# A change to a kernel

A Trainium2 kernel in raw Bass. Each change is traced through the code before it is run; then its result is given, and at the end why.

## The inputs

From the reference program:

~~~python
D_MODEL = 1024
BATCH = 1
SEQ = 512
DEPTH = 1
SB_HEADS = 8
SB_HEAD_DIM = 64
SB_WIDTH = SB_HEADS * SB_HEAD_DIM
MLA_HEADS = 8
MLA_NOPE_DIM = 64
MLA_ROPE_DIM = 32
MLA_V_DIM = 64
MLA_Q_RANK = 384
MLA_KV_RANK = 256
MLA_WIDTH = MLA_HEADS * MLA_V_DIM
MLA_QK_DIM = MLA_NOPE_DIM + MLA_ROPE_DIM
Q_BLOCK = 128
ROPE_BASE = 10000.0
EPS = 1e-6
SPLITS = (SB_WIDTH, SB_WIDTH, SB_WIDTH, SB_WIDTH,
          MLA_Q_RANK, MLA_KV_RANK, MLA_ROPE_DIM, MLA_WIDTH,
          D_MODEL, D_MODEL)
IN_WIDTH = int(sum(SPLITS))
SPLIT_POINTS = tuple(int(v) for v in np.cumsum(SPLITS)[:-1])
PLE_DIM = 256
MIX_WIDTH = D_MODEL
GDN_WIDTH = D_MODEL // 2
GDN_HEAD_DIM = 128
GDN_HEADS = GDN_WIDTH // GDN_HEAD_DIM
FOX_WIDTH = MIX_WIDTH - GDN_WIDTH
FOX_HEAD_DIM = 64
FOX_HEADS = FOX_WIDTH // FOX_HEAD_DIM
CONV_WIDTH = 4
CHUNK = 64
D_FF = -(-8 * D_MODEL // (3 * 256)) * 256
IN_SIZES = [3 * GDN_WIDTH, GDN_WIDTH, GDN_HEADS, GDN_HEADS, 3 * FOX_WIDTH, FOX_HEADS]
def setup_inputs(seed=0):
    out = dict(first_inputs(seed))
    for name, value in second_inputs(seed + 1).items():
        if name != "x":
            out[name + "_2"] = value
    return out
def setup_inputs(seed=0):
    import zlib
    import numpy as np
    out = dict(_drawn_inputs(seed))
    spreads = {}
    factors = {'b_ada': 7.882,
     'norm_gain': 8.0,
     'q_norm_gain': 8.0,
     'w_uq': 5.191,
     'kv_norm_gain': 8.0,
     'ple_norm_w_2': 3.625}
    for name, (base, spread) in spreads.items():
        noise = np.random.default_rng([zlib.crc32(name.encode()), seed]).standard_normal(out[name].shape)
        drawn = base * np.exp(spread * noise) if base else spread * noise
        out[name] = __import__('jax').numpy.asarray(drawn.astype(out[name].dtype))
    for name, factor in factors.items():
        out[name] = (out[name] * factor).astype(out[name].dtype)
    return out
~~~

## The kernel

This version passes the check below. Parts that the changes do not touch are left out, as marked.

~~~python
import math
from contextlib import ExitStack
import concourse.bass as bass
import numpy as np
from concourse import mybir
F32 = mybir.dt.float32
F32R = mybir.dt.float32r
I32 = mybir.dt.int32
BF16 = mybir.dt.bfloat16
ALU = mybir.AluOpType
ACT = mybir.ActivationFunctionType
AX = mybir.AxisListType
S = 512
# ... lines 14 to 17 left out
FFB = 22
EXPLN = "natural_log_exp_and_others"
SILU = "silu_and_others"
O_IDENT, O_NIDENT, O_ONES, O_NONES, O_TRI, O_COL = 0, 128, 256, 384, 512, 640
# ... lines 22 to 31 left out
RIGHT = {1: 0, 5: 1, 7: 2, 2: 3, 3: 4, 4: 5, 6: 6}
QUARTER = 128 * 4 * 128
RUN = FFB * QUARTER // 128
# ... lines 35 to 54 left out
PRODUCTS = products()
AT = {k: i for i, k in enumerate(PRODUCTS)}
# ... lines 57 to 77 left out
    def __init__(self, sem, keys, step=1):
        self.sem = sem
# ... lines 80 to 84 left out
        self.sem, self.n = sem, 0
# ... lines 86 to 91 left out
    def wait_ge(self, sem, value):
        if self.met.get(id(sem), 0) < value:
            self.met[id(sem)] = value
            self.eng.wait_ge(sem, value)
# ... lines 96 to 114 left out
HALVES = (0, 1)
# ... lines 116 to 157 left out
def build(nc, w_all, cst_d, rc_d, gc_d, rm_d, vec_d, x_d, xn_d, c_d, pos_d, ada_d, p_d, ln_d, out_d):
# ... lines 159 to 170 left out
    with top:
        def sem(n):
            return top.enter_context(nc.semaphore(n))
        def sig(n, keys=(0,), step=1):
            return Sig(sem(n), keys, step)
        def sb(stack, name, shape, dt=F32):
            return stack.enter_context(nc.sbuf_tensor(name, shape, dt))
        PB = [top.enter_context(nc.psum_tensor(f"pb{i}", [128, 512], F32)) for i in range(8)]
# ... lines 179 to 191 left out
        sq = sb(top, "sq", [128, 2, S])
        ssq = sb(top, "ssq", [128, S])
        rsb = sb(top, "rsb", [128, S])
        tmpf = sb(top, "tmpf", [128, 2, S])
        ple = nc.dram_tensor("ple_scratch", (8, 128, S), F32, kind="Internal").ap()
        sums = nc.dram_tensor("w_sums", (4, 128 * RUN), F32, kind="Internal").ap()
# ... lines 198 to 208 left out
        junk2 = rsb[:, :].bitcast(BF16)
# ... lines 210 to 236 left out
        with ExitStack() as s5:
            mhi = sb(s5, "mhi", [128, NB, S], F32R)
            mlo = sb(s5, "mlo", [128, NB, S], F32R)
            ssq2 = sb(s5, "ssq2", [128, S])
# ... lines 241 to 276 left out
        NM, X = fk, fv
        with ExitStack() as hs:
            hlo3 = sb(hs, "hlo3", [128, NB, S], F32R)
        k2.close()
        with ExitStack() as fw:
            xq4 = sb(fw, "xq4", [128, 4, 3, 256])
            sb(fw, "pad5", [128, 26112])
            xqs = sb(fw, "xqs", [128, 2, 6, 256])
# ... lines 285 to 292 stand in the diff
        with ExitStack() as fd:
            hhi4 = sb(fd, "hhi4", [128, NB, S], F32R)
            hlo4 = sb(fd, "hlo4", [128, NB, S], F32R)
            opBh, opBl, opCh, opCl = (sb(fd, n, [128, FK, 256], F32R) for n in ("opBh", "opBl", "opCh", "opCl"))
            xt0, xt1, xt2 = (sb(fd, f"xt{t_}", [128, D]) for t_ in range(3))
        with ExitStack() as fs:
            sb(fs, "pad8", [128, 43, 256])
# ... lines 300 to 316 left out
        nat = rsb[:, :].rearrange("p (a b) -> p a b", a=4)
        fP5, fPT5 = (x[:, :, :].rearrange("p a b -> p (a b)").rearrange("p (a b) -> p a b", b=S) for x in (fP, fPT))
        l2sq = [sq[:, 0, :], sq[:, 1, :], cbt2[:, 0, :], cbt2[:, 1, :]] + [fP5[:, k, :] for k in range(4)]
        l2rt = [tmpf[:, 0, :], tmpf[:, 1, :]] + [fPT5[:, k, :] for k in range(5)] + [fP5[:, 4, :]]
        EG = [fP5[:, h, :] for h in range(4)]
        SD = [sq[:, 0, :], sq[:, 1, :], cbt2[:, 0, :], cbt2[:, 1, :]]
        KD = [tmpf[:, 0, :], tmpf[:, 1, :], fPT5[:, 0, :], fPT5[:, 1, :]]
# ... lines 324 to 326 left out
        pp_, sg_ = tmpf, ssq
        squares = [ssq[:, :]] + [x[:, i, :] for x, i in ((sq, 0), (sq, 1), (sq, 0), (sq, 1), (tmpf, 0), (tmpf, 1), (sq, 0))]
        U, W = X, NM
# ... lines 330 to 334 left out
        p5d, hg = sq, sq
        dump = [x[:, :].bitcast(BF16)[:, 512 * k:512 * k + 512] for x in (ssq, rsb) for k in range(2)]
        s5 = (bcst[:, :, :].rearrange("p a b -> p (a b)").bitcast(F32), cst[:, O_NONES:O_NONES + 256])
# ... lines 338 to 363 left out
        def weights_of(name, idx):
# ... lines 365 to 367 left out
            hi, lo = (x.rearrange("p (k n) -> p k n", k=kb) for x in split_at(w, kb * n))
            return hi, lo, w
# ... lines 370 to 384 left out
        def quarter(kind, q, u):
            at = QOFF + (q * FFB + u) * QUARTER
            src = sums[q, u * QUARTER:(u + 1) * QUARTER] if kind == "sum" else w_all[at:at + QUARTER]
# ... lines 388 to 410 left out
        def inverse(pr, p0=0, p1=128):
            return X[p0:p1, pr, :].rearrange("p (a b) -> p a b", a=8)
        def turned(pr, p0=0, p1=128):
            return X[p0:p1, 2 + pr, :].rearrange("p (a b) -> p a b", a=8)
# ... lines 415 to 434 left out
        PROD = sig("pe_prod", PRODUCTS)
# ... lines 436 to 448 left out
        RSQ = sig("act_rsqrt", [(k, s_) for k in ("x", "cq", "kv", "r1", "n12", *range(8), "ffn", "ple2", "ple0", "fin2", "fin0", "fin1")
                                for s_ in ("ln", "exp")])
# ... lines 451 to 459 left out
        NRM = sig("pe_nrm", ("cq", "kv", "r1", "n12", *range(8), "ffn", "columns", *(("x", i) for i in range(8)),
# ... lines 461 to 480 left out
        TXR = sig("dve_txr", [(r, m) for r in "ow" for m in range(8)])
        G12, ALX, ROW1, LG1, LG2, ROW2 = (
            sig(n) for n in ("dve_g12", "act_al", "dve_row1", "dve_lg1", "act_lg2", "dve_row2"))
        FQK, TX1B, ROWT = sig("dve_fqk", range(8)), sig("dve_tx1b", range(8)), sig("pe_rowt")
        NAT, COL1, COLS, FV = sig("dve_nat"), sig("dve_col1"), sig("act_cols"), sig("act_fv", (0, 1))
        CZERO, CVE, GQ = sig("pool_czero"), sig("dve_cve", range(12)), sig("dve_gq", range(12))
        FV2, CBM, CB = sig("dve_fv2", (3, 2)), sig("pe_cb", range(8)), sig("cb_read", range(8))
        GQS, GZ, GZS = sig("act_gqs", range(12)), sig("dve_gz", range(4)), sig("act_gzs", range(4))
# ... lines 489 to 506 stand in the diff
        OPH, OPL = sig("act_op", PARTS), sig("dve_op", PARTS)
        H4H, H4L = sig("act_h4", range(8)), sig("dve_h4", range(8))
        PGT, FIN = sig("act_pgt", range(len(UNITS))), sig("dve_fin", ("first", (2, 0), (2, 1), (3, 0), (3, 1), "gain0", "gain1", 0, (1, 1)))
        DTAIL = sig("dve_tail", [(k, i) for i in range(len(UNITS)) for k in ("m", "x")])
        ROOTS = [(2, "sums"), (0, "sums"), (2, "sum"), (3, "sum"), (0, "sum"), (1, "all")]
        RF = sig("dve_rf", ROOTS)
# ... lines 513 to 523 left out
        def used(w):
            name, idx = PLAN[w][:2]
            if name == "st":
                return PROD(PRODUCTS[2 * idx + 1])
# ... lines 528 to 532 left out
        def sync_program(e):
            S_ = Queue(e)
            loaded = [0]
            def load(upto):
                while loaded[0] < min(upto, len(PLAN)):
                    i = loaded[0]
                    if i == len(PLAN) - 1:
                        S_.wait_ge(*FV_(("late", 1)))
# ... lines 541 to 601 left out
        def pool_program(e):
# ... lines 603 to 617 left out
            for step_ in (2048.0, 1.0):
                G.wait_ge(*GPS.tick())
                e.tensor_scalar(rn[:, :], ang[:, :], 1 / (2 * math.pi * step_), 12582912.0, ALU.mult, ALU.add
# ... lines 621 to 623 left out
                for pt in parts:
# ... lines 625 to 627 left out
                    e.tensor_tensor(ang[:, :], ang[:, :], rk[:, :], ALU.add).then_inc(GPS.sem, 1)
# ... lines 629 to 633 left out
            e.tensor_tensor(krs[64:96, :], tmpf[64:96, 0, :], tmpf[64:96, 1, :], ALU.add).then_inc(ROPED.sem, 1)
            done = [0]
            def sum_step(out, src, add, run=RUN):
                for c in range(0, run, 2048):
# ... lines 638 to 641 left out
                    if add:
                        e.dma_start(o, i, accum_op=ALU.add).then_inc(SUMS[n % 3].sem, 16)
# ... lines 644 to 657 left out
            G.wait_ge(*RSQ(("n12", "exp")))
# ... lines 659 to 689 left out
        def tensor_program(e):
            T = Queue(e)
            free = [[] for _ in range(8)]
            def mm(out, lhs, rhs, start, stop):
                return e.matmul(out, lhs, rhs, start=start, stop=stop, skip_group_check=True)
# ... lines 695 to 697 left out
            def mm3(out, lh, ll, rh, rl, start, stop):
                mm(out, lh, rl, start, False)
                mm(out, ll, rh, False, False)
                return mm(out, lh, rh, False, stop)
            def project(name, idx, m, b, act, q=0, n0=0, k0=0, start=True, stop=True, mark=None):
                hi, lo, w = weights_of(name, idx)
# ... lines 704 to 708 left out
                for k in range(kn):
                    T.wait_ge(*LO(key(k0 + k)))
# ... lines 711 to 715 left out
            def project_group(chs, act, order=range(8), split=True, between=None, alone=0):
                ah, al, key = act
                order = list(order)
                def high(name, idx, m, b, k):
                    hi, lo, w = weights_of(name, idx)
# ... lines 721 to 729 left out
                def low(name, idx, m, b, k):
                    hi, lo, w = weights_of(name, idx)
# ... lines 732 to 751 left out
            def project_nat(name, banks, act, between=None):
                ah, al, key = act
                for c in range(4):
                    if c == 2 and between is not None:
                        between()
                    hi, lo, w = weights_of(name, c)
# ... lines 758 to 789 left out
            for m in range(8):
                f, t_ = m // 4, m % 4
                hi, lo, w = weights_of("pp", f)
# ... lines 793 to 904 left out
            hi, lo, w = weights_of("uv", 0)
# ... lines 906 to 1185 left out
            for pr in PAIRS:
                T.wait_ge(*VD(("x", 5, pr)))
                bank(4 * pr)
                for j in range(8):
                    t = mm(PB[4 * pr][64:128, 64 * j:64 * j + 64], beside(NM, pr)[:, j, :], inverse(pr, 0, 64)[:, j, :], True, True)
# ... lines 1191 to 1193 left out
            for pr in PAIRS:
# ... lines 1195 to 1197 left out
                for j in range(8):
                    t = mm(PB[4 * pr + 2][0:64, 64 * j:64 * j + 64], prod(pr, 64, 128)[:, j, :], diag(Y, pr, 1)[:, j, :], True, True)
                t.then_inc(PD.sem, 1)
                free[4 * pr + 2] = [AD(("y", 6, pr))]
            def inv_u(t_):
                b = GB["u", t_]
                bank(b)
                for h in range(4):
                    t = mm(PB[b][:, 128 * h:128 * h + 128], hh(Y, h, t_), hh(VBN, h, t_), True, True)
# ... lines 1207 to 1216 left out
            def chunk_state(c):
                bank(2 + c % 2)
                for h in range(4):
                    t = mm(PB[2 + c % 2][:, 128 * h:128 * h + 128], hh(KDEC, h, c), news(c)[:, 128 * h:128 * h + 128],
# ... lines 1221 to 1223 left out
            def chunk_out(c):
                for h in range(4):
                    t = mm(PB[4 + c % 2][:, 128 * h:128 * h + 128], hh(QKT, h, c), news(c)[:, 128 * h:128 * h + 128],
# ... lines 1227 to 1247 left out
            for c in range(1, 4):
# ... lines 1249 to 1251 left out
                for h in range(4):
                    t = mm(PB[c % 2][:, 128 * h:128 * h + 128], hh(W, h, c), st2[:, c % 2, 128 * h:128 * h + 128], True, True)
# ... lines 1254 to 1256 left out
                for h in range(4):
                    mm(PB[4 + c % 2][:, 128 * h:128 * h + 128], hh(gq, h, c), st2[:, c % 2, 128 * h:128 * h + 128], h == 0, False)
# ... lines 1259 to 1268 left out
            for m in range(8):
                if m > 3:
                    project("wo2", m, 128, m, oact)
                free[m] = [TXR(("w", m))]
            def product(p_, u):
                hi, lo, w = weights_of("st", AT[p_, u] // 2)
                k0, x = 4 * (AT[p_, u] % 2), RIGHT[p_]
                b = FF_BANK[p_] + 4 * (u % 2)
                T.wait_ge(*WLO(w))
                if p_ in (1, 5):
                    bank(b)
                elif p_ in (6, 2):
# ... lines 1281 to 1300 stand in the diff
                    t = mm(PB[6][:, t_:t_ + 1], rsb[:, 128 * t_:128 * t_ + 128], ident[:, 0:1], True, True)
                t.then_inc(NRM.sem, 1)
                free[6] = [FV_(("columns", 0))]
            def turn_in(i):
                t_, f = BLOCKS[i]
                bank(TURN_BANK[i % 2])
                for k in range(4):
                    t = e.transpose(PB[TURN_BANK[i % 2]][:, 128 * k:128 * k + 128], hh(xT, 4 * f + k, t_), ident)
                t.then_inc(NRM.sem, 1)
                free[TURN_BANK[i % 2]] = [FA(("x_in", i))]
            def turn_back(i):
                b = BACK_BANK[i % 4]
                bank(b)
                T.wait_ge(*FV_(("x_d", i)))
# ... lines 1315 to 1318 left out
            for s_, (p_, j) in enumerate(DOWN):
                n = DOWN_P.index(p_)
                hi, lo, w = weights_of("dn", s_ // 2)
# ... lines 1322 to 1329 left out
                if j == 0:
                    if p_ == 6:
                        T.wait_ge(*FA(("seed_d", 1)))
                    if p_ in (7, 3):
                        T.wait_ge(*FV_(("third", 1)))
                    if p_ == 4:
                        T.wait_ge(*FV_(("late", 1)))
                for tb in range(2):
# ... lines 1338 to 1341 left out
                    t = mm3(PB[b][:, :], oph[n % 3][:, j, c], opl[n % 3][:, j, c], hi[:, s_ % 2, :], lo[:, s_ % 2, :],
                            j == 0 and p_ in (1, 5), j == FK - 1)
                t.then_inc(DONE.sem, 1)
                if (p_, j) == (5, FK - 1):
                    free[2], free[6] = [FA(("p5_d", 0))], [FA(("p5_d", 1))]
                if (p_, j) == (2, FK - 1):
                    free[0], free[4] = [FV_(("x_d", 0))], [FV_(("x_d", 1))]
            for b, i in ((3, 4), (7, 5), (1, 6), (5, 7)):
                free[b] = [FV_(("x_d", i))]
            for i, (f, t_, c0, wd) in enumerate(UNITS):
# ... lines 1352 to 1355 left out
                for j in range(4):
                    hi, lo, w = weights_of("pg", 4 * f + j)
                    T.wait_ge(*WLO(w))
                    for q in range(2):
                        k = 2 * j + q
                        T.wait_ge(*H4L(max(BLOCKS.index((t_, x)) for x in range(k // 4 + 1))))
                        t = mm3(PB[b][:, 0:wd], hh(hhi4, k, t_), hh(hlo4, k, t_), hi[:, q, c0:c0 + wd], lo[:, q, c0:c0 + wd],
# ... lines 1363 to 1367 left out
        def scalar_program(e):
            A = Queue(e)
            split_to = [0]
            def copy(out, in_, **kw):
                return e.activation(out, in_, ACT.Copy, **kw)
            def conv(name, idx=0, look=LOOK):
                while split_to[0] < min(PIDX[name, idx] + 1 + look, len(PLAN)):
# ... lines 1375 to 1380 left out
                    hi = split_at(w, n)[0]
                    if PLAN[i][0] == "pg":
                        for q in range(2):
                            c, k = slice(512 * q, 512 * q + 512), 2 * (PLAN[i][1] % 4) + q
                            t = copy(hi[:, c], raw_of(i)[:, c], scale=vc(V_PN + k))
                        t.then_inc(WHI.sem, 1)
                    else:
                        copy(hi, raw[:, i % NRAW, 0:n]).then_inc(WHI.sem, 1)
            def root(dst, b, n, key, bias=eps_c, scale=0.0):
                A.wait_ge(*NRM(key))
                e.activation(dst, PB[b][:, :], ACT.Ln, bias=bias, scale=1.0 / n).then_inc(RSQ.sem, 1)
                A.wait_ge(*RSQ((key, "ln")))
                e.activation(dst, dst, ACT.Exp, scale=-0.5, bias=scale).then_inc(RSQ.sem, 1)
# ... lines 1394 to 1397 left out
            def x_square(t_):
                A.wait_ge(*XIN[t_]())
                e.activation((sq, tmpf)[t_ // 2][:, :, :].rearrange("p a b -> p (a b)"), xn[:, t_, :], ACT.Square,
                             accum_out=rsx[:, t_:t_ + 1]).then_inc(XSQ.sem, 1)
            def modulated(b):
# ... lines 1403 to 1406 left out
                for out, sem_ in ((hhi[:, b, :], HI1.sem), (tmpf[:, b % 2, :], HI.sem)):
# ... lines 1408 to 1413 left out
            for m in range(8):
# ... lines 1415 to 1421 left out
                if m == 5:
# ... lines 1423 to 1425 left out
                    e.activation(rsx[:, :], rsx[:, :], ACT.Ln, bias=eps_c, scale=1.0 / D).then_inc(RSQ.sem, 1)
                    A.wait_ge(*RSQ(("x", "ln")))
                    e.activation(rsx[:, :], rsx[:, :], ACT.Exp, scale=-0.5).then_inc(RSQ.sem, 1)
# ... lines 1429 to 1530 left out
            def rotary_rows(r):
                A.wait_ge(*KCB(("sum", r)))
                for i in range(4):
                    copy(qc[64:96, 4 * r + i, :], (sq, tmpf)[r][32 * i:32 * i + 32, 1, :]).then_inc(QC.sem, 1)
# ... lines 1535 to 1633 left out
            for m in range(8):
                if m > 1:
                    conv("wo", m)
                A.wait_ge(*TXR(("o", m)))
# ... lines 1638 to 1641 left out
                e.activation(sq[:, 1, :] if m else ssq[:, :], xT[:, m, :], ACT.Square).then_inc(SQ.sem, 1)
                if m > 1:
                    A.wait_ge(*SS(("o", 2 * m - 1)))
                e.activation(sq[:, 0, :] if m else ssq2[:, :], xT[:, m, :], ACT.Square, scale=vc(V_N1 + m)
                             ).then_inc(SQ.sem, 1)
            conv("small")
            root(rsb[:, :], 6, D, "r1")
# ... lines 1649 to 1740 left out
            for t_ in range(4):
                A.wait_ge(*PD(("ro", t_)))
                for h in range(4):
                    c = slice(128 * h, 128 * h + 128)
                    t = e.activation(sq[:, t_ % 2, c], PB[4 + t_ % 2][:, c], ACT.Square, accum_out=rso[:, t_, h:h + 1])
# ... lines 1746 to 1753 left out
            def scaled(m):
                A.wait_ge(*TXR(("w", m)))
                if m > 5:
                    A.wait_ge(*LO(("w", m - 2)))
                copy(xq4[:, m, 0:3:2, :] if m < 4 else xqs[:, m % 2, 0:2, :], xT[:, m, :].rearrange("p (a b) -> p a b", a=2),
                     scale=vc(V_FN + m)).then_inc(FA.sem, 1)
            def square_in(m):
                A.wait_ge(*TXR(("w", m)))
# ... lines 1762 to 1764 left out
            def combined_high(m):
                A.wait_ge(*FV_(("x", m)))
                if m < 4:
                    copy(xhi[:, m, 0:2, :], xq4[:, m, 0:2, :]).then_inc(HI.sem, 1)
                else:
                    copy(xhi[:, m - 4, 2:7, :], xqs[:, m % 2, 1:6, :]).then_inc(HI.sem, 1)
            for m in range(7):
                conv("wo2", 0, m + 4)
                scaled(m)
                square_in(m)
                combined_high(m)
            scaled(7)
            square_in(7)
            def seed(u):
# ... lines 1779 to 1789 stand in the diff
            def act_high(u):
                A.wait_ge(*FV_(("a", u)))
                copy(opAh[:, u, :], act_of(u, 0, 1, 256)[:, 0, :], scale=-1.0).then_inc(HI.sem, 1)
            def conv_for(p_, u):
                conv("st", AT[p_, u] // 2)
# ... lines 1795 to 1806 stand in the diff
            act_high(0)
            for u in range(2, FFB):
# ... lines 1809 to 1818 stand in the diff
            silu(FFB - 1)
            def part_high(n, i):
                if n in SUMMED:
                    A.wait_ge(*L2N((n, i)))
                    src = part(ops, n, i)
                else:
                    A.wait_ge(*FV_(("sums", FFB - 1)))
                    A.wait_ge(*(PROD(PRODUCTS[-1]) if n == 2 else DONE((DOWN_P[n - 3], FK - 1))))
                    src = side({2: "AD", 4: "D", 5: "DB", 6: "CD"}[n], i)
                copy(part(oph, n, i), src).then_inc(OPH.sem, 1)
            def down_seed(tb):
                A.wait_ge(*DONE((1, FK - 1)))
                A.wait_ge(*FV_(("a", FFB - 1)))
                copy(PB[DOWN_BANK[6][tb]][:, :], PB[DOWN_BANK[1][tb]][:, :]).then_inc(FA.sem, 1)
            def down_fifth(tb):
                A.wait_ge(*DONE((5, FK - 1)))
                copy(p5d[:, tb, :], PB[DOWN_BANK[5][tb]][:, :]).then_inc(FA.sem, 1)
            def turned_in(i):
                A.wait_ge(*NRM(("x", i)))
                copy(half_of(i), PB[TURN_BANK[i % 2]][:, :]).then_inc(FA.sem, 1)
            def square_of(i):
                t_, f = BLOCKS[i]
                A.wait_ge(*FV_(("x_d", i)))
                e.activation(dump[i % 4], half_of(i), ACT.Square, scale=1 / 16, accum_out=psq[:, f, t_:t_ + 1]).then_inc(FA.sem, 1)
# ... lines 1843 to 1846 left out
            def gate_root(t0):
                c = slice(t0, t0 + 2)
                A.wait_ge(*RF((t0, "sums")))
                e.activation(rp[:, c], rp[:, c], ACT.Ln, bias=eps4_c).then_inc(RSQ.sem, 1)
                A.wait_ge(*RSQ((f"ple{t0}", "ln")))
                e.activation(rp[:, c], rp[:, c], ACT.Exp, scale=-0.5).then_inc(RSQ.sem, 1)
# ... lines 1853 to 1875 left out
            def gate(i):
                f, t_, c0, wd = UNITS[i]
                A.wait_ge(*PGU(i))
                A.wait_ge(*RSQ((f"ple{t_ - t_ % 2}", "exp")))
                if i > 1:
                    A.wait_ge(*DTAIL(("x", i - 2)))
                e.activation(tmpf[:, i % 2, 0:wd], PB[UNIT_BANK[i]][:, 0:wd], ACT.Tanh, scale=rp[:, t_:t_ + 1]).then_inc(PGT.sem, 1)
# ... lines 1883 to 1892 left out
            def final_root(key, c):
                e.activation(rf[:, c], rf[:, c], ACT.Ln, bias=eps_c).then_inc(RSQ.sem, 1)
                A.wait_ge(*RSQ((key, "ln")))
                e.activation(rf[:, c], rf[:, c], ACT.Exp, scale=-0.5).then_inc(RSQ.sem, 1)
# ... lines 1897 to 1917 left out
            A.wait_ge(*RSQ(("fin1", "exp")))
# ... lines 1919 to 1922 left out
        def vector_program(e):
            V = Queue(e)
            split_to = [0]
            def tt(out, a, b, op):
                return e.tensor_tensor(out, a, b, op)
            def stt(out, a, s, b, op0, op1):
                return e.scalar_tensor_tensor(out, a, s, b, op0, op1)
            def ada(n):
# ... lines 1931 to 1935 left out
                e.tensor_tensor_reduce(out=junk[:, :], in0=ada_slot(n), in1=cbt[:, :], scale=vc(V_NG + at - 8) if 8 <= at < 16 else 1.0,
                                       scalar=mod0[:, at:at + 1],
                                       op0=ALU.mult, op1=ALU.add, accum_out=mod[:, at:at + 1]).then_inc(ADA.sem, 1)
            def x_square(t_):
                V.wait_ge(*XIN[t_]())
                e.tensor_tensor_reduce(out=junk2[:, :], in0=xn[:, t_, :], in1=xn[:, t_, :], scale=1.0, scalar=0.0,
                                       op0=ALU.mult, op1=ALU.add, accum_out=rsx[:, t_:t_ + 1]).then_inc(XSD.sem, 1)
            def conv(name, idx=0, look=LOOK):
                while split_to[0] < min(PIDX[name, idx] + 1 + look, len(PLAN)):
# ... lines 1945 to 1948 left out
                    hi, lo = split_at(w, n)
                    if PLAN[i][0] == "pg":
                        for q in range(2):
                            c, k = slice(512 * q, 512 * q + 512), 2 * (PLAN[i][1] % 4) + q
                            t = stt(lo[:, c], raw_of(i)[:, c], vc(V_PN + k), fr(hi[:, c]), ALU.mult, ALU.subtract)
                        t.then_inc(WLO.sem, 1)
                    else:
                        tt(lo, raw[:, i % NRAW, 0:n], fr(hi), ALU.subtract).then_inc(WLO.sem, 1)
            def low(key, out, src, hi):
                V.wait_ge(*HI(key))
                tt(out, src, fr(hi), ALU.subtract).then_inc(LO.sem, 1)
            def sum_in(r, k, src, dst):
                V.wait_ge(*SQ((r, k)))
                tt(dst, dst, src, ALU.add).then_inc(SS.sem, 1)
# ... lines 1963 to 1975 left out
            stt(mod0[:, 8:16], mod0[:, 8:16], one_c, vec[:, V_NG:V_NG + 8], ALU.add, ALU.mult).then_inc(DVS.sem, 1)
            V.wait_ge(*DVS.tick())
            for n in range(16):
                ada(n)
                if n == 1:
# ... lines 1981 to 1986 left out
                    V.wait_ge(*RSQ(("x", "exp")))
# ... lines 1988 to 2033 left out
            def latent_normed(key, lo_, n_, g_):
                V.wait_ge(*RSQ((key, "exp")))
                for m in range(n_):
                    k = lo_ + m
                    V.wait_ge(*SQ(("c", k)))
                    stt(gbt[:, k, :], gbt[:, k, :], vc(g_ + m), rsb[:, :], ALU.mult, ALU.mult).then_inc(CQN.sem, 1)
# ... lines 2040 to 2125 left out
            for r in range(2):
# ... lines 2127 to 2130 left out
                tt(buf[:, 1, :], buf[:, 1, :], buf[:, 0, :], ALU.add).then_inc(KCB.sem, 1)
# ... lines 2132 to 2185 left out
            def filler_b():
# ... lines 2187 to 2194 left out
                for m in range(8):
                    V.wait_ge(*proj("wa", m // 2, m % 2))
                    V.wait_ge(*TGA(m))
                    stt(gax[:, m, :], gax[:, m, :], 1.0, PB[WA_BANK[m]][:, :], ALU.add, ALU.mult).then_inc(WAE.sem, 1)
# ... lines 2199 to 2238 left out
            for m in range(9):
                if m < 8:
                    V.wait_ge(*proj("wb", m // 2, m % 2))
                    V.wait_ge(*TGB(m))
                    stt(gbt[:, m, :], gbt[:, m, :], 1.0, PB[m % 4][:, :], ALU.add, ALU.mult).then_inc(WBE.sem, 1)
                    V.wait_ge(*WBE(m))
                    tt(gbt[:, m, :], gbt[:, m, :], gax[:, m, :], ALU.add).then_inc(MG.sem, 1)
# ... lines 2246 to 2253 left out
            for m in range(8):
# ... lines 2255 to 2258 left out
                stt(xT[:, m, :], PB[4 + m if m < 2 else (m - 2) % 4][:, :], mod[:, 16 + m:17 + m], xT[:, m, :], ALU.mult,
                    ALU.add).then_inc(TXR.sem, 1)
# ... lines 2261 to 2269 left out
            stt(ssq2[:, :], ssq[:, :], EPS, ssq2[:, :], ALU.mult, ALU.add).then_inc(SS.sem, 1)
            rs2 = ssq[:, :]
            conv("small")
            tt(pr_[:, 0:1], vc(V_DT, 0, 96), vc(V_FB, 0, 96), ALU.add).then_inc(DVS.sem, 1)
# ... lines 2274 to 2277 left out
            V.wait_ge(*RSQ(("n12", "exp")))
            tt(rowt[0:96, :], PB[3][0:96, :], rs2[0:96, :], ALU.mult).then_inc(DVS.sem, 1)
            V.wait_ge(*DVS.tick())
            e.tensor_scalar(rowt[0:96, :], rowt[0:96, :], pr_[:, 0:1], s1c, ALU.add, ALU.mult).then_inc(ROW1.sem, 1)
            V.wait_ge(*ROW1())
            e.tensor_scalar(lg[:, :], rowt[0:96, :], 40.0, None, ALU.min).then_inc(LG1.sem, 1)
            for m in range(8):
# ... lines 2285 to 2287 left out
                if m < 4:
                    stt(fqo[:, m, :], PB[m if m < 3 else 7][:, :], 0.125, rs2, ALU.mult, ALU.mult).then_inc(FQK.sem, 1)
                else:
                    tt(fk[:, m - 4, :], PB[m][:, :], rs2, ALU.mult).then_inc(FQK.sem, 1)
                if m == 4:
# ... lines 2293 to 2298 left out
                    e.tensor_tensor_scan(rowt[0:96, :], rmk[:, :], lg[:, :], 0.0, ALU.mult, ALU.add).then_inc(DVS.sem, 1)
# ... lines 2300 to 2302 left out
                    c3 = rowt[0:4, :].rearrange("p (c j) -> p c j", j=128)
# ... lines 2304 to 2307 left out
                if m > 3:
                    V.wait_ge(*RSQ(("r1", "exp")))
                    for k in (2 * m - 8, 2 * m - 7):
                        stt(xT[:, k, :], xT[:, k, :], vc(V_N1 + k), rsb[:, :], ALU.mult, ALU.mult).then_inc(TX1B.sem, 1)
# ... lines 2312 to 2317 left out
            tt(cols[:, 1, :, :], nat[:, :, 0:4], nat[:, :, 32:36], ALU.add).then_inc(COL1.sem, 1)
            V.wait_ge(*HI(("n", 0)))
            stt(nlo[:, :, :], nat[:, :, 0:4], -1.0, fr(nhi[:, :, :]), ALU.mult, ALU.subtract).then_inc(LO.sem, 1)
# ... lines 2321 to 2359 left out
            for m in range(4):
# ... lines 2361 to 2363 left out
                for k in ((), (0, 1, 2, 3), (4, 5, 6, 7), ())[m]:
                    V.wait_ge(*RSQ((k, "exp")))
# ... lines 2366 to 2419 left out
            def turn_32(lv, pr):
                V.wait_ge(*VD(("x", lv, pr)))
                e.transpose(X[:, 2 + pr, :], X[:, pr, :]).then_inc(VD.sem, 1)
# ... lines 2423 to 2444 left out
            def gated(t_):
# ... lines 2446 to 2448 left out
                stt(gzs[:, :, c], v3(PB[6 + t_ % 2][:, :]), vc(V_GN), gzs[:, :, c], ALU.mult, ALU.mult).then_inc(VD.sem, 1)
# ... lines 2450 to 2457 left out
            for c in range(1, 4):
# ... lines 2459 to 2463 left out
                if c < 3:
# ... lines 2465 to 2467 left out
                    tt(st2[:, (c + 1) % 2, :], sg_[:, :], PB[2 + c % 2][:, :], ALU.add).then_inc(VD.sem, 1)
# ... lines 2469 to 2479 left out
            def residual(r, m, b):
                tt(xT[:, m, :], xT[:, m, :], PB[b][:, :], ALU.add).then_inc(TXR.sem, 1)
# ... lines 2482 to 2485 left out
            for m in range(8):
# ... lines 2487 to 2489 left out
                if m < 4:
                    V.wait_ge(*FA(("x", m)))
                    tt(x[:, m, 1, :], x[:, m, 0, :], x[:, m, 2, :], ALU.add).then_inc(FV_.sem, 1)
# ... lines 2493 to 2495 left out
                    low(("w", m), xlo[:, m, 0:2, :], x[:, m, 0:2, :], xhi[:, m, 0:2, :])
                else:
                    V.wait_ge(*TXR(("w", m)))
                    if m > 5:
                        V.wait_ge(*LO(("w", m - 2)))
                    stt(y[:, 2:4, :], xT[:, m, :].rearrange("p (a b) -> p a b", a=2), vc(V_FN + m), x[:, k, 0:3:2, :],
                        ALU.mult, ALU.subtract)
                    V.wait_ge(*FA(("x", m)))
                    stt(y[:, 4, :], y[:, 0, :], -1.0, y[:, 1, :], ALU.mult, ALU.subtract)
                    stt(y[:, 5, :], x[:, k, 0, :], -1.0, y[:, 1, :], ALU.mult, ALU.subtract).then_inc(FV_.sem, 1)
                    if m < 7:
                        conv("wo2", 0, m + 4)
                    else:
                        square_sum(4)
                        square_sum(5)
# ... lines 2511 to 2520 stand in the diff
                    V.wait_ge(*TXR(("w", g + 3)))
                    if u:
# ... lines 2523 to 2547 stand in the diff
                    stt(opAl[:, u, :], act_of(u, 0, 1, 256)[:, 0, :], -1.0, fr(opAh[:, u, :]), ALU.mult, ALU.subtract
                        ).then_inc(LO.sem, 1)
                    return
                V.wait_ge(*FV_(("a", u)))
                k_, d_ = act_of(u - FK)[:, 0, :], act_of(u, 256, 1, 256)[:, 0, :]
                c_ = act_of(u, 0, 1, 256)[:, 0, :]
                tt(k_[:, 256:512], d_, k_[:, 256:512], ALU.subtract)
                tt(k_[:, 0:256], k_[:, 0:256], d_, ALU.subtract)
                tt(c_, c_, d_, ALU.subtract).then_inc(FV_.sem, 1)
# ... lines 2557 to 2571 left out
            for u in range(2, FFB):
# ... lines 2573 to 2580 left out
                if u < FFB - 1:
# ... lines 2582 to 2584 left out
            gate_early(FFB - 1)
            up_late(FFB - 1)
            conv_for(2, FFB - 1)
            gate_late(FFB - 1)
            conv("st", len(PRODUCTS) // 2 - 1)
            gated_up(FFB - 1)
            act_low(FFB - 1)
            def part_sum(n, i):
                if i == 0:
                    V.wait_ge(*FV_(("sums", FFB - 1)))
                    V.wait_ge(*(PROD(PRODUCTS[-1]) if n == 1 else DONE((DOWN_P[0], FK - 1))))
                if n == 1:
                    t = stt(part(ops, n, i), side("DB", i), -1.0, side("AD", i), ALU.mult, ALU.subtract)
# ... lines 2598 to 2603 left out
            def root_columns():
                V.wait_ge(*NRM("columns"))
                e.tensor_copy(rsc[:, 0:4], PB[6][:, 0:4]).then_inc(FV_.sem, 1)
                V.wait_ge(*FV_(("columns", 0)))
                e.tensor_scalar(rsc[:, 4:8], rsc[:, 0:4], -1.0, None, ALU.mult).then_inc(FV_.sem, 1)
            def down_third(tb):
                V.wait_ge(*DONE((6, FK - 1)))
                V.wait_ge(*FA(("p5_d", tb)))
                V.wait_ge(*FV_(("columns", 1)))
                tt(PB[DOWN_BANK[3][tb]][:, :], PB[DOWN_BANK[6][tb]][:, :], p5d[:, tb, :], ALU.add).then_inc(FV_.sem, 1)
            def down_late(tb):
                V.wait_ge(*DONE((7, FK - 1)))
                tt(tmpf[:, tb, :], PB[DOWN_BANK[7][tb]][:, :], p5d[:, tb, :], ALU.add).then_inc(FV_.sem, 1)
            def add_down(i):
                t_, f = BLOCKS[i]
                V.wait_ge(*FA(("x_in", i)))
                if i in (2, 3):
                    V.wait_ge(*FV_(("late", i - 2)))
                    src = tmpf[:, i - 2, :]
# ... lines 2623 to 2627 left out
                stt(half_of(i), src, rsc[:, r:r + 1], half_of(i), ALU.mult, ALU.add).then_inc(FV_.sem, 1)
# ... lines 2629 to 2631 left out
            def gate_root(t0):
                V.wait_ge(*FA(("sq_d", {2: 5, 0: 7}[t0])))
                c = slice(t0, t0 + 2)
                tt(rp[:, c], psq[:, 0, c], psq[:, 1, c], ALU.add).then_inc(RF.sem, 1)
# ... lines 2636 to 2671 left out
            def gate_out(i):
                f, t_, c0, wd = UNITS[i]
                s_, x_ = tmpf[:, i % 2, 0:wd], xt[t_][:, 512 * f + c0:512 * f + c0 + wd]
                V.wait_ge(*PLIN())
                V.wait_ge(*PGT(i))
                stt(s_, s_, 1.0, plr[:, 4 * f + t_, c0:c0 + wd], ALU.add, ALU.mult).then_inc(DTAIL.sem, 1)
                V.wait_ge(*DTAIL(("m", i)))
                tt(x_, x_, s_, ALU.add).then_inc(DTAIL.sem, 1)
            def squares_sum(i):
                f, t_, c0, wd = UNITS[i]
                V.wait_ge(*SQ(("f", i)))
                tt(rf[:, t_:t_ + 1], fsq[:, 0, t_:t_ + 1], fsq[:, 1, t_:t_ + 1], ALU.add).then_inc(RF.sem, 1)
# ... lines 2684 to 2687 left out
            def final_out(t_, f):
                c = slice(512 * f, 512 * f + 512)
                V.wait_ge(*LNIN())
                stt(outT[:, t_, c], xt[t_][:, c], rf[:, t_:t_ + 1], lnr[:, c], ALU.mult, ALU.mult).then_inc(FIN.sem, 1)
            for i in range(len(UNITS)):
# ... lines 2693 to 2701 left out
                if i == 5:
                    V.wait_ge(*RSQ(("fin2", "exp")))
# ... lines 2704 to 2712 left out
            e.tensor_tensor_reduce(out=dump[0][:, 0:512], in0=xt1[:, 512:1024], in1=xt1[:, 512:1024], scale=1 / 1024,
                                   scalar=fsq[:, 0, 1:2], op0=ALU.mult, op1=ALU.add, accum_out=rf[:, 1:2]).then_inc(RF.sem, 1)
            V.wait_ge(*RSQ(("fin0", "exp")))
            V.wait_ge(*FIN("gain1"))
            e.tensor_scalar(outT[:, 0, :], outT[:, 0, :], rf[:, 0:1], None, ALU.mult).then_inc(FIN.sem, 1)
            V.wait_ge(*RSQ(("fin1", "exp")))
# ... lines 2719 to 2752 left out
def blocks_of(w, cols, k0=0, kb=None):
# ... lines 2754 to 2808 left out
        for k0 in (0, 4):
# ... lines 2810 to 2857 left out
~~~

## The check

Each version is built for the chip and then run in the instruction-level simulator with its race detector on. The run must end, and the outputs must be finite and agree with the reference within bounds. A version can fail by a data race, a semaphore race, a deadlock, NaN or inf, wrong values, a read of memory that it has not written, or a refusal by the build. The simulator fills memory that was never written with NaN and refuses most reads of bytes that still belong to an earlier tile.

## Change 1, to the kernel above

~~~diff
--- before.py
+++ after.py
@@ -285,8 +285,8 @@
         with ExitStack() as ff:
             aF0 = sb(ff, "aF0", [128, 15, S])
             sb(ff, "pad7", [128, S])
-            xhi = sb(ff, "xhi", [128, 4, 7, 256], F32R)
-            xlo = sb(ff, "xlo", [128, 4, 7, 256], F32R)
+            xhl = sb(ff, "xhl", [128, 2, 4, 7, 256], F32R)
+            xhi, xlo = (xhl[:, i, :, :, :] for i in HALVES)
             aF1 = sb(ff, "aF1", [128, 7, S])
             opAh, opAl = (sb(ff, n, [128, FK, 256], F32R) for n in ("opAh", "opAl"))
             xt3 = sb(ff, "xt3", [128, D])
@@ -489,18 +489,26 @@
         L2S, L2N = sig("dve_l2s", range(8)), sig("dve_l2n", [*range(8), *((n, i) for n, i in PARTS if n in SUMMED)])
         YI, YJ, RG = sig("pool_y", range(3)), sig("dve_y"), sig("pool_rg", (1, 2))
         PD, AD, VD = (sig(n, keys) for n, keys in zip(("pe_delta", "act_delta", "dve_delta"), delta_order()))
-        ACT_FF = [("x", m) for m in range(8)] + [(k, u) for u in (0, 1) for k in ("seed", "p5")] + [("silu", 0)]
+        ACT_FF = [("x", m) for m in range(8)] + [("seed", 0), ("seed", 1), ("c3", 0), ("c3", 1), ("silu", 0)]
         DVE_FF = [("x", m) for m in range(8)]
-        DVE_FF += [("c12", 0), ("c22", 0), ("c12", 1), ("g", 0, 0), ("g", 0, 1), ("g", 1, 0), ("a", 0)]
+        def early(u):
+            return [("sum0", u), ("g", u, 0)]
+        def late(u):
+            return [("sum1", u), ("g", u, 1)]
+        def third(u):
+            return [("p5", u), ("c12", u)]
+        def up(u):
+            return [("sum2", u), ("c22", u)]
+        DVE_FF += third(0) + up(0) + third(1) + early(0) + late(0) + early(1) + [("sum3", 0), ("a", 0)]
         for u in range(2, FFB):
-            ACT_FF += [("seed", u), ("p5", u), ("silu", u - 1)]
-            DVE_FF += [("c22", u - 1), ("g", u - 1, 1), ("c12", u), ("a", u - 1)]
-            DVE_FF += [("g", u, 0)] if u < FFB - 1 else []
+            ACT_FF += [("seed", u), ("silu", u - 1), ("c3", u)]
+            DVE_FF += up(u - 1) + late(u - 1) + third(u) + [("sum3", u - 1), ("a", u - 1)]
+            DVE_FF += early(u) if u < FFB - 1 else []
             DVE_FF += [("sums", u - 1)] if u - 1 >= FK else []
-            DVE_FF += [("g", u, 0)] if u == FFB - 1 else []
+            DVE_FF += early(u) if u == FFB - 1 else []
         ACT_FF += [("silu", FFB - 1)] + [(k, b) for k in ("seed_d", "p5_d") for b in (0, 1)]
         ACT_FF += [("x_in", i) for i in range(8)] + [("sq_d", i) for i in range(8)]
-        DVE_FF += [("c22", FFB - 1), ("g", FFB - 1, 1), ("a", FFB - 1), ("sums", FFB - 1), ("columns", 0), ("columns", 1)]
+        DVE_FF += up(FFB - 1) + late(FFB - 1) + [("sum3", FFB - 1), ("a", FFB - 1), ("sums", FFB - 1), ("columns", 0), ("columns", 1)]
         DVE_FF += [("third", 0), ("third", 1), ("x_d", 0), ("x_d", 1), ("late", 0), ("late", 1)] + [("x_d", i) for i in range(2, 8)]
         FA, FV_ = sig("act_ff", ACT_FF), sig("dve_ff", DVE_FF)
         DONE, PGU = sig("pe_down", DOWN), sig("pe_pg", range(len(UNITS)))
@@ -1281,20 +1289,22 @@
                     T.wait_ge(*FA(("seed", u)))
                 else:
                     T.wait_ge(*FV_((("c22" if p_ == 4 else "c12"), u)))
+                    T.wait_ge(*FA(("c3", u)))
                 for k in range(4):
                     T.wait_ge(*LO(("w", k if x < 2 else k + 4)))
-                    t = mm3(PB[b][:, 0:256], hi[:, k0 + k, :], lo[:, k0 + k, :], xhi[:, k, x, :], xlo[:, k, x, :],
-                            k == 0 and p_ in (1, 5), k == 3)
+                    mm(PB[b][:, :].rearrange("p (a n) -> p a n", a=2), hi[:, k0 + k, :], xhl[:, :, k, x, :],
+                       k == 0 and p_ in (1, 5), False)
+                    t = mm(PB[b][:, 0:256], lo[:, k0 + k, :], xhi[:, k, x, :], False, k == 3)
                 t.then_inc(PROD.sem, 1)
                 if p_ in (1, 5):
-                    free[b] = [FV_(("g", u, 0)) if p_ == 1 else FA(("p5", u))]
+                    free[b] = [FV_(("g", u, 0)) if p_ == 1 else FV_(("p5", u))]
             for p_, u in PRODUCTS:
                 product(p_, u)
                 if (p_, u) == (7, 0):
                     T.wait_ge(*SS(("w", 7)))
                     sum_squares(7, "ffn", ssq[:, :])
             for b, u in ((0, FFB - 2), (4, FFB - 1)):
-                free[b], free[b + 2] = [FV_(("g", u, 0))], [FA(("p5", u))]
+                free[b], free[b + 2] = [FV_(("g", u, 0))], [FV_(("p5", u))]
             def columns_of_root():
                 bank(6)
                 for t_ in range(4):
@@ -1779,11 +1789,14 @@
                 a, b = 4 * (u % 2), 4 * (u % 2) + 1
                 A.wait_ge(*PROD((1, u)))
                 A.wait_ge(*(FV_(("a", u - 2)) if u > 1 else TXR(("w", b))))
-                copy(PB[b][:, 0:256], PB[a][:, 0:256]).then_inc(FA.sem, 1)
-            def fifth(u):
-                A.wait_ge(*PROD((5, u)))
-                A.wait_ge(*(FV_(("c22", u - 2)) if u > 1 else TXR(("w", 7))))
-                copy(s5[u % 2], PB[2 + 4 * (u % 2)][:, 0:256]).then_inc(FA.sem, 1)
+                copy(PB[b][:, :], PB[a][:, :]).then_inc(FA.sem, 1)
+            def third_rest(u):
+                b = 4 * (u % 2) + 3
+                A.wait_ge(*PROD((6, u)))
+                A.wait_ge(*(FV_(("g", u - 2, 1)) if u > 1 else TXR(("w", b))))
+                if u == 1:
+                    A.wait_ge(*RSQ(("ffn", "ln")))
+                copy(PB[b][:, 256:512], PB[b - 2][:, 256:512]).then_inc(FA.sem, 1)
             def silu(u):
                 A.wait_ge(*FV_(("g", u, 1)))
                 e.activation(tmpf[:, u % 2, :], tmpf[:, u % 2, :], ACT.Silu).then_inc(FA.sem, 1)
@@ -1795,12 +1808,12 @@
             seed(0)
             combined_high(7)
             conv("st", 0, LOOK + 1)
-            fifth(0)
             seed(1)
-            fifth(1)
             conv_for(7, 0)
+            third_rest(0)
             root(rsb[:, :], 7, D, "ffn")
             e.preload_act_table_set(SILU)
+            third_rest(1)
             conv_for(3, 0)
             silu(0)
             conv_for(4, 0)
@@ -1809,10 +1822,10 @@
                 conv_for(1, u)
                 seed(u)
                 conv_for(5, u)
-                fifth(u)
                 conv_for(3, u - 1)
                 silu(u - 1)
                 conv_for(4, u - 1)
+                third_rest(u)
                 if u - 1 < FK:
                     act_high(u - 1)
             conv("st", len(PRODUCTS) // 2 - 1)
@@ -2511,10 +2524,16 @@
                     low(("w", m), xlo[:, k, 2:7, :], y[:, 1:6, :], xhi[:, k, 2:7, :])
             conv("st", 0, LOOK + 1)
             square_sum(6)
+            def folded(out, b):
+                return e.tensor_reduce(out, PB[b][:, :].rearrange("p (a n) -> p n a", a=2), AX.X, ALU.add)
             def third_seed(u):
                 g = 4 * (u % 2)
+                V.wait_ge(*PROD((5, u)))
+                if u < 2:
+                    V.wait_ge(*TXR(("w", 7)))
+                folded(s5[u % 2], g + 2).then_inc(FV_.sem, 1)
+                V.wait_ge(*FV_(("p5", u)))
                 V.wait_ge(*PROD((6, u)))
-                V.wait_ge(*FA(("p5", u)))
                 if u > 1:
                     V.wait_ge(*FV_(("g", u - 2, 1)))
                 else:
@@ -2523,25 +2542,35 @@
                         V.wait_ge(*RSQ(("ffn", "ln")))
                 tt(PB[g + 3][:, 0:256], PB[g + 1][:, 0:256], s5[u % 2], ALU.add).then_inc(FV_.sem, 1)
             def up_late(u):
+                b, x_ = 4 * (u % 2) + 1, sq[:, u % 2, 256:512]
                 V.wait_ge(*PROD((7, u)))
                 V.wait_ge(*(FV_(("a", u - 2)) if u > 1 else SS(("w", 7))))
-                tt(sq[:, u % 2, 256:512], PB[4 * (u % 2) + 1][:, 0:256], s5[u % 2], ALU.add).then_inc(FV_.sem, 1)
+                tt(x_, PB[b][:, 0:256], s5[u % 2], ALU.add).then_inc(FV_.sem, 1)
+                V.wait_ge(*FV_(("sum2", u)))
+                tt(x_, x_, PB[b][:, 256:512], ALU.add).then_inc(FV_.sem, 1)
             def gate_early(u):
+                b, x_ = 4 * (u % 2), tmpf[:, u % 2, 0:256]
                 V.wait_ge(*PROD((2, u)))
                 V.wait_ge(*RSQ(("ffn", "exp")))
-                tt(tmpf[:, u % 2, 0:256], PB[4 * (u % 2)][:, 0:256], rsb[:, 0:256], ALU.mult).then_inc(FV_.sem, 1)
+                folded(x_, b).then_inc(FV_.sem, 1)
+                V.wait_ge(*FV_(("sum0", u)))
+                tt(x_, x_, rsb[:, 0:256], ALU.mult).then_inc(FV_.sem, 1)
             def gate_late(u):
+                b, x_ = 4 * (u % 2) + 3, tmpf[:, u % 2, 256:512]
                 V.wait_ge(*PROD((3, u)))
-                stt(tmpf[:, u % 2, 256:512], PB[4 * (u % 2) + 3][:, 0:256], -1.0, rsb[:, 256:512], ALU.mult, ALU.mult
-                    ).then_inc(FV_.sem, 1)
+                folded(x_, b).then_inc(FV_.sem, 1)
+                V.wait_ge(*FV_(("sum1", u)))
+                stt(x_, x_, -1.0, rsb[:, 256:512], ALU.mult, ALU.mult).then_inc(FV_.sem, 1)
             def gated_up(u):
-                s_ = tmpf[:, u % 2, :]
-                V.wait_ge(*FA(("silu", u)))
+                s_, b, x_ = tmpf[:, u % 2, :], 4 * (u % 2) + 1, sq[:, u % 2, 0:256]
                 V.wait_ge(*FV_(("c22", u)))
                 a_ = act_of(u)[:, 0, :]
+                V.wait_ge(*PROD((4, u)))
+                folded(x_, b).then_inc(FV_.sem, 1)
+                V.wait_ge(*FA(("silu", u)))
                 tt(a_[:, 256:512], s_[:, 256:512], sq[:, u % 2, 256:512], ALU.mult)
-                V.wait_ge(*PROD((4, u)))
-                tt(a_[:, 0:256], PB[4 * (u % 2) + 1][:, 0:256], s_[:, 0:256], ALU.mult).then_inc(FV_.sem, 1)
+                V.wait_ge(*FV_(("sum3", u)))
+                tt(a_[:, 0:256], x_, s_[:, 0:256], ALU.mult).then_inc(FV_.sem, 1)
             def act_low(u):
                 if u < FK:
                     V.wait_ge(*HI(("a", u)))
~~~

### Trace

1. The hunks in order.
- Allocation: `xhi` and `xlo` become the two slices of `xhl` [128, 2, 4, 7, 256], with the same bytes in total.
- Key lists: `p5` moves from `ACT_FF` to `DVE_FF`; `c3` joins `ACT_FF`; `sum0` to `sum3` join `DVE_FF`.
- `product`: one 512-column matmul into the whole of `PB[b]`, a 256-column one into `PB[b][:, 0:256]`, and a new wait on `c3`.
- ACT: `seed` copies whole banks; `fifth` goes; `third_rest` copies columns 256:512 of bank g+1 to bank g+3, where g = 4*(u%2). The calls move.
- DVE: `folded` reduces a bank's two halves. `third_seed`, `up_late`, `gate_early`, `gate_late` and `gated_up` gain fold steps, and `gated_up` writes `sq[:, u%2, 0:256]`.

2. Allocation and operands. Two tensors of 4*7*256 words become one of twice that, so the space is unchanged. `xhl[:, :, k, x, :]` is [128, 2, 256] with element steps 7168 and 1, and partitions come from dim 0 alone. The two writers still write `xhi[:, m, 0:2, :]`, `xlo[:, k, 2:7, :]` and the like; `LO` follows `HI` for each k, so both halves exist at `T.wait_ge(*LO(...))`. The output is 2*256 = 512 fp32 columns, exactly one 2 KiB bank. This closes.

3. Do the products still add up? Columns 0:256 collect hi·xhi + lo·xhi and columns 256:512 collect hi·xlo, the same three terms. For p_ 1 and 5, `start` at k == 0 sits only on the first, bank-wide matmul, so the second one accumulates on bits that matmul set. For the other products nothing starts, and banks 1, 3, 5 and 7 need set bits over columns 256:512. The `wo2` results that `TXR(("w", m))` consumes were read as `PB[b][:, :]`, full width; bank 7 is then written again by `sum_squares(7, "ffn", ...)` and read whole by `root`. No start touches g+1 or g+3 inside the loop, so the bits stay set. Engine copies do not alter the bits, as the Trainium skill's page on PSUM states, so the seeds are added to.

4. Algebra of the halves. `seed` gives g+1 both halves of p1; p6 adds both. `third_seed` writes g+3 columns 0:256 as g+1 low half + folded p5, and `third_rest` writes columns 256:512 from g+1's other half. Folding after p3 gives p1+p6+p5+p3. `up_late` adds both halves and `s5`. `gated_up` folds g+1 after p4. All match the former sums.

5. Semaphore key order. Trip u = 0, 1 on ACT: seed 0, seed 1, `third_rest(0)`, `third_rest(1)`, `silu(0)`; the list reads seed 0, seed 1, c3 0, c3 1, silu 0. Trip u = 2: seed 2, silu 1, c3 2, and the calls run `seed(2)`, `silu(1)`, `third_rest(2)`. On DVE for u = 2: sum2 1, c22 1, sum1 1, g 1 1, p5 2, c12 2, sum3 1, a 1, sum0 2, g 2 0, each new key standing directly before its former partner. The tail reads sum2, c22, sum1, g, sum3, a, sums for 21, as the printed calls run. The DVE calls for u = 0 and 1 are partly left out. No count disagrees.

6. Could ACT block? `third_rest(0)` waits PROD((6,0)). p7 of u = 0 on PE needs `c12` and `c3` of u = 0, and `root` comes after it. `third_rest(1)` follows `root`, and waits PROD((6,1)), which needs seed 1, already issued. `seed(1)` waits PROD((1,1)); the former `fifth(1)` stood before `conv_for(7, 0)` and needed the later (5,1), so that order was satisfiable. No cycle appears.

7. Does the removal of `fifth` lose a wait? `third_seed` now waits PROD((5,u)) itself, and TXR(("w", 7)) for u < 2. `s5[u%2]` is read by `up_late(u-2)`, and DVE's own wait on `sum2` of u-2 there covers that read before it is rewritten. `free[b]` for p5 becomes `FV_(("p5", u))`, incremented by the fold. The read-after-write steps each have a wait: p5, sum0, sum1, sum2, sum3. `sq[:, u%2, 0:256]` was last a square buffer; `up_late(0)` has waited `SS(("w", 7))` before `gated_up` runs. This closes.

8. Who touches banks g+1 and g+3 after p6? PE: p7 and p3 wait on both `c12` and `c3`, so PE stays out. DVE in `third_seed`: `tt(PB[g + 3][:, 0:256], PB[g + 1][:, 0:256], s5[u % 2], ALU.add)`. ACT in `third_rest`: `copy(PB[b][:, 256:512], PB[b - 2][:, 256:512])` with b = g+3. For u = 0 both read bank 1 and write bank 3, on all four quadrants; for u = 1 banks 5 and 7. The columns are disjoint, but is either instruction ordered after the other?

9. Waits for u = 0: DVE has PROD((5,0)), p5, TXR, PROD((6,0)); ACT has PROD((6,0)) and TXR(("w", 3)). Neither waits on the other's `c12` or `c3`. For u = 1 both wait for the `ffn` logarithm and PROD((6,1)); ACT's own extra Exp precedes its copy but does not order it against DVE. For u = 2 both wait PROD((6,2)) and g(0,1); ACT also passes `silu(1)`, hence g(1,1), which DVE issues before `third(2)`; this orders ACT after g(1,1), not after c12 2. For u = 21 it is the same. DVE's `conv` waits for ACT's hi splits, but those printed for the matching product stand before `third_rest(u)` on ACT, so they do not put the DVE add after the copy.

10. What that means. The PSUM page of the Trainium skill says ACT and DVE accesses to one bank and quadrant at once collide even at disjoint columns, reads against reads included, and that guarding has to go by bank and quadrant. Here both start from the same PROD((6,u)) release, on two banks, for 22 values of u. Before the change ACT's `fifth` read only bank g+2 while DVE used g+1 and g+3 after it, so no such pair existed.

11. Weighing. Values, key order, SBUF size, bits and deadlock all came out clean. The one fault is the unordered ACT/DVE pair on banks g+1 and g+3, met first at u = 0. Overlap in time is schedule dependent, but the missing order is present on every schedule. The forecast is a report of a PSUM bank conflict between `third_rest` and `third_seed`.

Verdict before the run: it fails with a data race (chance of passing: 24 in 100).

### Result

The version failed with a data race.

~~~text
PsumBankConflict: PSUM bank conflict (core 0): DVE READ(pb1) and the earlier Activation READ(pb1) both use PSUM bank 1, partitions 0-31, and nothing orders them: the earlier instruction is Activation instruction #531 and engine DVE is only synchronized with Activation instructions through #527.
Prior Instruction I-2018 : ACT Activation wait:S[pe_prod]>=5 out=[dt.float32@pb3_set+256:[[512, 128], [1, 256]]] in=[dt.float32@pb1_set+256:[[512, 128], [1, 256]], 0, 1, 0] func=ActivationFunctionType.Copy  update:S[act_ff]++1
Current Instruction I-4202 : DVE TensorTensor wait:S[pe_prod]>=5 out=[dt.float32@pb3_set:[[512, 128], [1, 256]]] in=[dt.float32@pb1_set:[[512, 128], [1, 256]], dt.float32@bcst_set:[[256, 128], [1, 256]]] op=AluOpType.add  update:S[dve_ff]++1
~~~

## Trying a fix

Steps 8 to 10 of the trace found this: Activation I-2018 is `third_rest(0)` reading pb1, and DVE I-4202 is the `third_seed(0)` add, both released by `pe_prod` >= 5. DVE is synchronized only through Activation #527, short of #531; a wait on `c3` supplies it.

~~~diff
--- before.py
+++ after.py
@@ -2541,4 +2541,5 @@
                     if u:
                         V.wait_ge(*RSQ(("ffn", "ln")))
+                V.wait_ge(*FA(("c3", u)))
                 tt(PB[g + 3][:, 0:256], PB[g + 1][:, 0:256], s5[u % 2], ALU.add).then_inc(FV_.sem, 1)
             def up_late(u):
~~~

`c3` counts the ACT copy's completion, so the DVE add follows it on banks g+1 and g+3 for every u, and no key or tile changes. `third_rest(u)` waits on `PROD`, `TXR`, the ffn logarithm or `g` of u-2, all ahead of `c12`. The risk is a deadlock through ACT's left-out conversion waits before `third_rest(u)`, or a later fault still hidden; both look less likely than a pass. Chance of passing: 77 in 100.

The patched version passed the check.

The pass confirms that one wait settles the conflict with finite, agreeing outputs and no deadlock in the simulator; the patched version was not run on a chip. It cures the fault: `V.wait_ge(*FA(("c3", u)))` waits for the copy's own increment. It gives up the overlap of that copy with the add, which the shared banks forbid, and it holds the DVE queue at that point until ACT has finished the copy and so has worked through the instructions queued ahead of it, `silu(u - 1)` among them from u = 2 on. The forecast rightly left the hidden conversion waits as a risk. The printed code shows no second place to mend.

## Why change 1 failed

What decides is the bank and quadrant, not the columns: the Trainium skill's PSUM page counts ACT against DVE on one bank and quadrant at once as a collision, reads against reads included. Before the change `third_seed` had the same add, but ACT had no `third_rest`. Its `fifth` read bank g+2, and DVE waited for that through `p5`.

By that page a chip would be harmed whenever the copy and the add overlap in time: `PSUM_COLLISION`, wrong reads, mostly dropped writes.

The trace in hindsight. The forecast of the trace was right, and steps 8 to 10 decided it: same banks, disjoint columns, one shared release, no wait either way. Step 11 named u = 0 as the first meeting, where the check stopped.

Some remarks went further than the printed lines. Step 3's "No start touches g+1 or g+3 inside the loop" is unsupported: `sum_squares(7, "ffn", ssq[:, :])` is called inside the product loop, aimed at bank 7 (g+3 for u = 1), and its body is left out. Step 9's remark on DVE's `conv` also rests on left-out wait lines. Step 5 admits unseen DVE calls for u = 0 and 1, but most DVE calls in the loop over u from 2 are left out too, so its "No count disagrees" is unsupported for DVE outside the printed tail. The pass of the patched version speaks for its values and order in the simulator, not for a chip.

To carry over. When a change lets ACT and DVE both touch one PSUM bank and quadrant, whatever the columns and for reads too, check that one access is ordered after the other, by a wait of one engine on the other or by a chain of waits through a third; a shared wait on the producer orders neither.
